# A change to a kernel

A Trainium2 kernel in raw Bass. Each change is traced through the code before it is run; then its result is given, and at the end why.

## The inputs

From the reference program:

~~~python
D_MODEL = 2048
BATCH = 1
SEQ = 512
DEPTH = 1
DEC_BATCH = 8
DEC_SEQ = 16
PAST_LEN = 256
CHUNK = 64
D_MIX = D_MODEL
D_A = D_MIX // 2
D_B = D_MIX - D_A
A_HEADS = 4
A_DV = D_A // A_HEADS
A_DQK = A_DV // 2
QK_W = 2 * A_HEADS * A_DQK
CONV_W = 4
B_GROUP = 16
B_GROUPS = D_B // B_GROUP
B_STATE = 64
D_FF = -(-8 * D_MODEL // (3 * 256)) * 256
N_IN = QK_W + 2 * D_A + 2 * A_HEADS + D_B
EPS = 1e-6
kernel_name = 'hymba_mlstm_s5_stream_step'
~~~

The reference program's inputs, by name, type and shape:

~~~text
x_prompt: float32 [1, 512, 2048]
x_sample: float32 [8, 16, 2048]
state_conv: float32 [1, 8, 3, 1024]
state_mlstm_c: float32 [1, 8, 4, 256, 128]
state_mlstm_n: float32 [1, 8, 4, 128]
state_mlstm_m: float32 [1, 8, 4]
state_s5_re: float32 [1, 8, 64, 64]
state_s5_im: float32 [1, 8, 64, 64]
g_pre_mix: float32 [1, 2048]
w_in: float32 [1, 2048, 4104]
w_conv: float32 [1, 4, 1024]
b_conv: float32 [1, 1024]
b_igate: float32 [1, 4]
b_fgate: float32 [1, 4]
g_mh: float32 [1, 1024]
s5_lam_re: float32 [1, 64, 64]
s5_lam_im: float32 [1, 64, 64]
s5_log_dt: float32 [1, 64]
s5_b_re: float32 [1, 64, 64, 16]
s5_b_im: float32 [1, 64, 64, 16]
s5_c_re: float32 [1, 64, 16, 64]
s5_c_im: float32 [1, 64, 16, 64]
s5_d: float32 [1, 1024]
w_glu: float32 [1, 1024, 1024]
b_glu: float32 [1, 1024]
w_out: float32 [1, 2048, 2048]
g_post_mix: float32 [1, 2048]
g_pre_ffn: float32 [1, 2048]
w_gate: float32 [1, 2048, 5632]
w_up: float32 [1, 2048, 5632]
w_down: float32 [1, 5632, 2048]
g_post_ffn: float32 [1, 2048]
~~~

## The kernel

This version passes the check below. Parts that the changes do not touch are left out, as marked.

~~~python
from contextlib import ExitStack
import numpy as np
import concourse.bass as bass
from concourse import mybir
from concourse.alu_op_type import AluOpType as ALU
F32 = mybir.dt.float32
F32R = mybir.dt.float32r
ACT = mybir.ActivationFunctionType
AX = mybir.AxisListType
P = 128
D = 2048
KT = D // P
SEQ, NB, DSEQ = 512, 8, 16
TT = (SEQ + NB * DSEQ) // P
T = TT * P
HALF = T // 2
SAMPLE = SEQ // P
H, DV, DQK = 4, 256, 128
# ... lines 19 to 21 left out
DB = D - DA
CONV = 4
HIST = CONV - 1
G, GI, NS = 64, 16, 64
PAIRS = G // 2
FR = P // GI
STEPS = T // FR
PSTEPS = SEQ // FR
BP = 4
BLOCKS = PAIRS // BP
DFF = 5632
FB = 512
NFB = DFF // FB
EPS = 1e-6
UNIT = 2048
U_S5, U_QK, U_V, U_OG = 0, 8, 16, 24
U_GLU, U_OUT, U_FFN = 32, 36, 52
# ... lines 39 to 46 left out
KB = 1024
# ... lines 48 to 51 left out
def build(nc, a, o):
    base = nc.sbuf_base + (-nc.sbuf_base) % 32
    CONST, RING, R1, R2 = 0, 7 * KB, 55 * KB, 135 * KB
    def at(name, shape, offset, dtype=F32):
        return nc.alloc_sbuf_tensor_at(name, shape, dtype, offset=base + offset)
    place = [CONST]
# ... lines 58 to 76 left out
    raw = [at(f"raw{s}", [P, UNIT], RING + 8 * KB * s) for s in range(2)]
    w_hi = [at(f"w_hi{s}", [P, UNIT], RING + 16 * KB + 8 * KB * s, F32R) for s in range(2)]
    w_lo = [at(f"w_lo{s}", [P, UNIT], RING + 32 * KB + 8 * KB * s, F32R) for s in range(2)]
    xt_hi = at("xt_hi", [P, KT, T], R1, F32R)
    xt_lo = at("xt_lo", [P, KT, T], R1 + 40 * KB, F32R)
# ... lines 82 to 88 stand in the diff
    dis = at("dis", [PAIRS, 16, P], R2 + 24 * KB)
    ldt = at("ldt", [PAIRS, 2, 2], R2 + 32 * KB)
    b_in = at("b_in", [P, 2, PAIRS, GI], R2 + 33 * KB)
# ... lines 92 to 107 left out
    u_in = at("u_in", [P, G, STEPS], R1)
    sst = at("sst", [P, 2, PAIRS, STEPS], R1 + 20 * KB)
    fin = at("fin", [P, 2, 1 + NB, PAIRS], R1 + 40 * KB)
    Q = R1 + 42 * KB + 256
    bpw = at("bpw", [P, 2, BP, P], Q)
    bwt = at("bwt", [P, 2, BP, P], Q + 4 * KB)
# ... lines 114 to 120 stand in the diff
    ctmp = at("ctmp", [P, BP, (FR + 1) * GI], Q + 32 * KB)
    btmp = at("btmp", [P, BP, P], Q + 34 * KB + 256)
    scan_tmp = at("scan_tmp", [P, 2, 2, PAIRS], Q + 36 * KB + 256)
# ... lines 124 to 146 left out
    z_hi = at("z_hi", [P, 8, T], R2, F32R)
    z_lo = at("z_lo", [P, 8, T], R2 + 20 * KB, F32R)
# ... lines 149 to 152 left out
    sq_out = at("sq_out", [P, DV], R2 + 71 * KB)
# ... lines 154 to 160 stand in the diff
    h_hi = at("h_hi", [P, 4, T], R2 + 40 * KB, F32R)
# ... lines 162 to 169 stand in the diff
    y_dram = dram("y_dram", (DB, T))
# ... lines 171 to 174 left out
    x_dram = dram("x_dram", (T, D))
    with ExitStack() as ctx:
        psum = ctx.enter_context(nc.psum_tensor("psum", [P, 8, 512], F32))
        def sem(name):
            return ctx.enter_context(nc.semaphore(name))
        raw_loaded = [sem(f"raw_loaded{s}") for s in range(2)]
# ... lines 181 to 187 stand in the diff
        tr_done, tr_hi, tr_lo = sem("tr_done"), sem("tr_hi"), sem("tr_lo")
# ... lines 189 to 196 left out
        tok_evac = sem("tok_evac")
# ... lines 198 to 208 left out
        v_done, v_evac = sem("v_done"), sem("v_evac")
# ... lines 210 to 216 stand in the diff
        arg_done, s_done, gb_done, kt_done = (
# ... lines 218 to 220 left out
        num_done, num_evac, dc_done, ct_ready = (
            sem("num_done"), sem("num_evac"), sem("dc_done"), sem("ct_ready"))
        h_stored = [sem(f"h_stored{s}") for s in range(2)]
        c0_loaded = [sem(f"c0_loaded{s}") for s in range(2)]
        c0_stored = [sem(f"c0_stored{s}") for s in range(2)]
        ctr_done, cts_ready, un_done, c_new = (
# ... lines 227 to 245 stand in the diff
            return a["x_sample"].rearrange("b t d -> (b t) d")
        w_in, w_glu, w_out = a["w_in"][0], a["w_glu"][0], a["w_out"][0]
        w_gate, w_up, w_down = a["w_gate"][0], a["w_up"][0], a["w_down"][0]
        def cols_of(w, col, width=P):
            return w[:, bass.ds(col, width)].rearrange("(k p) n -> p k n", p=P)
# ... lines 251 to 256 left out
        def output_powers(eng, after, k):
# ... lines 258 to 261 left out
            dst = [cpw[k % 2][:, r, :, :].rearrange("p q (k i) -> p q k i", i=GI) for r in range(2)]
            tmp = ctmp[:].rearrange("p q (k i) -> p q k i", i=GI)
            eng.tensor_tensor(dst[0], lr, cr, ALU.mult)
            after(eng.tensor_tensor(tmp, li, ci, ALU.mult))
            after(eng.tensor_tensor(dst[0], dst[0], tmp, ALU.add))
# ... lines 267 to 288 stand in the diff
                for j in range(2):
                    load(2 * i + j, j, cols_of(w_in, 2 * P * i + (COL_U + P * j)), KT)
            with sp.Fori(0, 4) as i:
# ... lines 292 to 301 left out
            sp.wait_ge(pe_done, 5 * U_GLU)
# ... lines 303 to 318 left out
                                 ).then_inc(c0_loaded[h % 2], 16)
# ... lines 320 to 328 stand in the diff
            load_c0(1)
            sp.wait_ge(tail_stored, 32)
            load_toep(0)
            load_toep(1)
            for h in range(H):
                sp.wait_ge(c_new, 4 * (h + 1))
                for v in range(2):
                    sp.dma_start(head_state(o["c_s"], h, v), c0n[h % 2][:, v, :, :]
                                 ).then_inc(c0_stored[h % 2], 16)
# ... lines 338 to 343 stand in the diff
                    sp.dma_start(
# ... lines 345 to 363 stand in the diff
                sp.dma_start(og_in[:].rearrange("p h v -> p (h v)"), og_dram[rows, :]).then_inc(oa_loaded, 16)
# ... lines 365 to 376 left out
            with sp.Fori(1, 4) as i:
                for j in range(4):
                    load(4 * i + (U_OUT + j), j % 2, rows_of(w_out, 4 * P * j, 512 * i), 4)
            for s in range(2):
# ... lines 381 to 393 stand in the diff
                load(U_FFN + 8 + j, j % 2, rows_of(w_down, 0, 512 * j), 4)
            with sp.Fori(1, NFB) as i:
                for j in range(4):
                    load(12 * i + (U_FFN + 2 * j), 0, cols_of(w_gate, FB * i + P * j), KT)
                    load(12 * i + (U_FFN + 2 * j + 1), 1, cols_of(w_up, FB * i + P * j), KT)
                for j in range(4):
# ... lines 400 to 412 stand in the diff
            PARTS = ((0, 0), (0, 1), (1, 0))
            def transpose_rows(src, first):
                for q in range(4):
                    n = first + q
                    if n >= 4:
                        pe.wait_ge(tr_lo, n - 3)
                    for k in range(4):
                        m = pe.transpose(psum[:, q, P * k:P * (k + 1)],
                                         src[:, P * (4 * q + k):P * (4 * q + k + 1)], ident[:])
                    m.then_inc(tr_done, 1)
# ... lines 423 to 435 left out
            def row_unit(slot, rows, k0, first, last):
                w = (w_hi[slot], w_lo[slot])
                for t in range(TT):
                    for k in range(4):
                        for wp, rp in PARTS:
                            m = pe.matmul(psum[:, t, :], rows[rp][:, k0 + k, P * t:P * (t + 1)],
                                          w[wp][:, 512 * k:512 * (k + 1)],
                                          start=(first and k == 0 and wp == 0 and rp == 0),
                                          stop=(last and k == 3 and wp == 1))
# ... lines 445 to 450 stand in the diff
                             rows_in[:, P * c:P * (c + 1)], ident[0:NROWS, 0:NROWS])
            pe.transpose(psum[:, 4, 320:320 + NB * H], n_in[:], ident[0:NB * H, 0:NB * H]
                         ).then_inc(small_tr, 1)
            for r in range(2):
                for k in range(8):
                    for g in range(2):
                        m = pe.matmul(psum[64 * g:64 * g + 64, 5 + r, 64 * k:64 * (k + 1)], cn[:, r, k, :],
# ... lines 458 to 466 stand in the diff
                channel_unit(j, 2 * j, xt).then_inc(pe_done, 5)
            with pe.Fori(1, 4) as i:
                for j in range(2):
                    pe.wait_ge(lo_ready, 2 * i + (j + 1))
                    pe.wait_ge(bank_free, 2 * i + (j - 1))
                    channel_unit(j, 2 * j, xt).then_inc(pe_done, 5)
# ... lines 473 to 554 left out
            for t in range(TT):
# ... lines 556 to 600 left out
                for h in range(H):
# ... lines 602 to 629 left out
                    if h:
                        pe.wait_ge(ct_ready, H * t + h)
                    pe.matmul(psum[:, 7, NB * h:NB * (h + 1)], ksb[:, h, :],
                              dt[:, h, DSEQ - 1::DSEQ], start=True, stop=True).then_inc(nn_done, 1)
            pe.wait_ge(ct_ready, H * TT)
# ... lines 635 to 648 left out
# ... lines 649 to 655 stand in the diff
                for q in range(BP):
# ... lines 657 to 663 stand in the diff
                                          sst[states, r, BP * k + q, :], start=False, stop=(r == 1))
# ... lines 665 to 675 left out
            pe.wait_ge(z_lo_ready, 8)
            pe.wait_ge(y_evac, 2 * BLOCKS)
            pe.wait_ge(fin_ev, 5)
            for j in range(4):
                pe.wait_ge(lo_ready, U_GLU + j + 1)
# ... lines 681 to 699 left out
            with pe.Fori(0, NFB) as i:
# ... lines 701 to 710 left out
                for j in range(4):
                    pe.wait_ge(lo_ready, 12 * i + (U_FFN + 8 + j + 1))
                    w = (w_hi[j % 2], w_lo[j % 2])
                    for t in range(TT):
# ... lines 715 to 732 left out
                        m.then_inc(pe_done, 1)
        @block.scalar
        def _(act):
            chained = [0]
            def after(ins):
                chained[0] += 1
                ins.then_inc(act_chain, 1)
                act.wait_ge(act_chain, chained[0])
            def split(half, s):
                act.wait_ge(raw_loaded[s], 16 * half + 16)
                act.wait_ge(pe_done, 10 * half + (5 * s - 5))
# ... lines 744 to 750 stand in the diff
                act.dma_start(dst, src).then_inc(small_loaded, 16)
# ... lines 752 to 765 left out
# ... lines 766 to 774 stand in the diff
                act.activation(stat[:, 2, n:n + 1], stat[:, 1, n:n + 1], ACT.Sqrt).then_inc(root_ready, 1)
            def tile_hi(dst, t, first):
                for q in range(4):
                    act.wait_ge(tr_done, first + q + 1)
# ... lines 779 to 790 stand in the diff
                           ACT.Copy).then_inc(small_ev, 1)
            act.wait_ge(small_tr, 2)
            act.wait_ge(normed, TT)
            act.activation(c0t[:, 0, :, :].rearrange("p a i -> p (a i)"), psum[:, 5, :],
                           ACT.Copy).then_inc(u_stored[1], 16)
            act.activation(c0t[:, 1, :, :].rearrange("p a i -> p (a i)"), psum[:, 6, :],
                           ACT.Copy, scale=-1.0).then_inc(small_ev, 1)
            act.wait_ge(gate_w_ready, 1)
            act.activation(gate_w_hi[:], gate_win[:], ACT.Copy).then_inc(dis_act, 1)
# ... lines 800 to 804 left out
            with act.Fori(0, 4) as i:
                for j in range(2):
                    act.wait_ge(pe_done, 10 * i + (5 * j + 5))
# ... lines 808 to 912 left out
            for t in range(TT):
# ... lines 914 to 927 left out
                for h in range(H):
# ... lines 929 to 935 left out
                    act.activation(hraw[t % 2][:, h, :], psum[:, 4 + h % 2, 0:VA1], ACT.Copy).then_inc(num_evac, 1)
                act.wait_ge(num_evac, H * (t + 1))
                act.dma_start(oa_dram[P * t:P * (t + 1), :],
                              hraw[t % 2][:].rearrange("p h v -> p (h v)")).then_inc(h_stored[t % 2], 16)
            act.wait_ge(fin_ev, 2)
            act.dma_start(o["c_p"][0, 0].rearrange("h (v p) d -> p (h v) d", v=2), cp_out[:]).then_inc(out_stored, 16)
            act.dma_start(o["n_p"][0, 0], np_out[:]).then_inc(out_stored, 16)
            act.wait_ge(fin_tr, 3)
            act.activation(ns_out[:], psum[0:NB * H, 6, P:2 * P], ACT.Copy).then_inc(fin_ev, 1)
            act.wait_ge(fin_tr, 4)
            act.activation(s5p_out[:].rearrange("a r p -> a (r p)"), psum[0:PAIRS, 0, 0:2 * P],
                           ACT.Copy).then_inc(fin_ev, 1)
            act.wait_ge(fin_tr, 5)
            act.activation(s5_io[:].rearrange("x r q p -> x (r q p)"), psum[:, 1, :],
                           ACT.Copy).then_inc(fin_ev, 1)
            act.wait_ge(fin_ev, 5)
            act.dma_start(o["n_s"][0].rearrange("b h d -> (b h) d"), ns_out[:]).then_inc(out_stored, 16)
            for r in range(2):
                act.dma_start(o[("s5re_p", "s5im_p")[r]][0, 0].rearrange("(a g) p -> a (g p)", g=2),
# ... lines 955 to 960 stand in the diff
                if k >= 2:
                    act.wait_ge(y_stored[k % 2], 16 * FR * (k // 2))
                for g in range(2):
# ... lines 964 to 978 stand in the diff
# ... lines 979 to 994 left out
            for j in range(4):
                for c in range(2):
                    n = 2 * j + c
                    act.wait_ge(pe_done, 5 * (U_GLU + j) + 2 + 3 * c)
# ... lines 999 to 1001 left out
                    act.activation(ot_hi[:, 8 + n, :], ob[:], ACT.Copy).then_inc(ob_hi, 1)
# ... lines 1003 to 1025 stand in the diff
                    bank = 4 * (p % 2)
                    if j < 8 and j % 2 == 0:
                        act.wait_ge(pe_done, 60 * i + (5 * (U_FFN + j) + 5))
# ... lines 1029 to 1032 left out
                    elif j < 8:
                        for h in range(2):
                            act.wait_ge(hid_ready, 8 * i + (2 * p + h + 1))
                            if p == 0 and h == 0:
                                act.wait_ge(pe_done, 60 * i + 5 * U_FFN)
                            act.activation(h_hi[:, p, HALF * h:HALF * (h + 1)], hid[:, h, :],
                                           ACT.Copy).then_inc(h_hi_ready, 1)
                    if not (last and j >= 10):
                        split(6 * i + ((U_FFN + 2 + j) // 2), j % 2)
# ... lines 1042 to 1050 stand in the diff
            def after(ins):
                chained[0] += 1
                ins.then_inc(dve_chain, 1)
                dve.wait_ge(dve_chain, chained[0])
            def split(n, s):
                dve.wait_ge(hi_ready, n + 1)
                dve.tensor_tensor(w_lo[s][:], raw[s][:], w_hi[s][:].bitcast(F32),
                                  ALU.subtract).then_inc(lo_ready, 1)
            def rms_factor(n):
                dve.wait_ge(ssq_ready, n + 1)
                dve.tensor_scalar(stat[:, 1, n:n + 1], stat[:, 0, n:n + 1], 1.0 / D, EPS, ALU.mult,
                                  ALU.add).then_inc(mean_ready, 1)
                dve.wait_ge(root_ready, n + 1)
                after(dve.reciprocal(stat[:, 3, n:n + 1], stat[:, 2, n:n + 1]))
                return stat[:, 3, n:n + 1]
            def tile_lo(hi, lo, t, first):
                for q in range(4):
                    dve.wait_ge(tr_hi, first + q + 1)
# ... lines 1069 to 1083 stand in the diff
                m = dve.tensor_copy(gate_win[:, 32 * g:32 * g + GP * KT].rearrange("p (k c) -> p k c", c=GP)[:, :, 0:4],
# ... lines 1085 to 1087 left out
            dve.tensor_tensor(gate_w_lo[:], gate_win[:], gate_w_hi[:].bitcast(F32),
                              ALU.subtract).then_inc(gate_w_ready, 1)
# ... lines 1090 to 1137 left out
            with dve.Fori(0, 4) as i:
                for j in range(2):
# ... lines 1140 to 1156 left out
                    for tap in range(CONV):
                        w = vec[:, tap:tap + 1]
                        for part in range(2):
                            if part == 0:
                                src, dst = buf[:, tap:tap + SEQ], conv_acc[:, 0:SEQ]
                            else:
                                src = streams(buf)[:, :, tap:tap + DSEQ]
                                dst = conv_acc[:, SEQ:].rearrange("p (b s) -> p b s", b=NB)
# ... lines 1165 to 1230 left out
            for k in range(BLOCKS):
# ... lines 1232 to 1242 left out
                dst = [bpw[:, r, :, :].rearrange("p q (k i) -> p q k i", k=FR) for r in range(2)]
# ... lines 1244 to 1260 left out
            for t in range(TT):
# ... lines 1262 to 1287 left out
                for h in range(H):
# ... lines 1289 to 1298 left out
                    for v2 in range(2):
                        for q in range(2):
                            dve.wait_ge(un_done, 4 * h + 2 * v2 + q + 1)
                            for b in range(4 * q, 4 * q + 4):
                                c0 = c0n[h % 2][:, v2, b, :]
                                m = dve.scalar_tensor_tensor(out=c0, in0=c0, scalar=decay[:, h, b:b + 1],
                                                             in1=psum[:, 2 * v2 + q, P * (b % 4):P * (b % 4 + 1)],
                                                             op0=ALU.mult, op1=ALU.add)
                            m.then_inc(c_new, 1)
                    after(dve.tensor_tensor(n_new[:, :, h], n0[:, :, h], decay[:, h, :], ALU.mult))
# ... lines 1309 to 1325 stand in the diff
                den = oa[:, :, DV]
# ... lines 1327 to 1333 left out
                dve.tensor_scalar(mean, mean, 1.0 / DV, EPS, ALU.mult, ALU.add).then_inc(oa_mean, 1)
# ... lines 1335 to 1351 left out
            for j in range(4):
                for c in range(2):
# ... lines 1354 to 1366 left out
                    dve.tensor_tensor(ot_lo[:, 8 + n, :], ob[:], ot_hi[:, 8 + n, :].bitcast(F32),
                                      ALU.subtract).then_inc(ob_lo, 1)
# ... lines 1369 to 1388 stand in the diff
                    bank = 4 * (p % 2)
                    if j < 8 and j % 2:
                        dve.wait_ge(pe_done, 60 * i + (5 * (U_FFN + j) + 5))
# ... lines 1392 to 1397 left out
                        for h in range(2):
                            dve.wait_ge(h_hi_ready, 8 * i + (2 * p + h + 1))
                            cols = (slice(None), p, slice(HALF * h, HALF * (h + 1)))
                            dve.tensor_tensor(h_lo[cols], hid[:, h, :], h_hi[cols].bitcast(F32),
                                              ALU.subtract).then_inc(h_lo_ready, 1)
# ... lines 1403 to 1408 stand in the diff
                            bank = q % 8 if q < 16 else q - 12
                            cols = slice(512 * (j - 8), 512 * (j - 7))
                            dve.tensor_tensor(acc[:, t, cols], acc[:, t, cols], psum[:, bank, :],
# ... lines 1412 to 1428 stand in the diff
            def after(ins):
                chained[0] += 1
                ins.then_inc(pool_chain, 1)
                pool.wait_ge(pool_chain, chained[0])
# ... lines 1433 to 1472 left out
            pool.wait_ge(v_evac, BLOCKS)
            pool.wait_ge(s5_state_in, 2)
            def advance(dst, state, tmp, done):
# ... lines 1476 to 1481 left out
                pool.tensor_tensor(dst, dst, tmp[0], ALU.add).then_inc(scan_step, 1)
                pool.wait_ge(scan_step, done + 3)
                pool.tensor_tensor(dst, dst, tmp[1], ALU.add).then_inc(scan_step, 1)
# ... lines 1485 to 1490 left out
# ... lines 1491 to 1498 stand in the diff
        "s5_d", "w_glu", "b_glu", "w_out", "g_post_mix", "g_pre_ffn", "w_gate", "w_up", "w_down",
# ... lines 1500 to 1519 left out
~~~

## The check

Each version is built for the chip and then run in the instruction-level simulator with its race detector on. The run must end, and the outputs must be finite and agree with the reference within bounds. A version can fail by a data race, a semaphore race, a deadlock, NaN or inf, wrong values, a read of memory that it has not written, or a refusal by the build. The simulator fills memory that was never written with NaN and refuses most reads of bytes that still belong to an earlier tile.

## Change 1, to the kernel above

~~~diff
--- before.py
+++ after.py
@@ -82,7 +82,8 @@
     qk = at("qk", [P, 8, T], R2)
     junk = at("junk", [P, D], R2)
     va = at("va", [P, TT, H, VA1], R2 + 20 * KB)
-    xrow = [at(f"xrow{s}", [P, D], R2 + (41 + 8 * s) * KB) for s in range(2)]
+    xrow = [at(f"xrow{s}", [P, D], place) for s, place in
+            enumerate((R2 + 41 * KB, R2 + 49 * KB, RING + 32 * KB, RING + 40 * KB))]
     gbc = at("gbc", [P, D], R2 + 57 * KB)
     cn = at("cn", [P, 2, 8, NS], R2 + 67 * KB + 512)
     rows_in = at("rows_in", [NROWS, QK], R2 + 20 * KB)
@@ -114,7 +115,7 @@
     cpw = [at(f"cpw{s}", [P, 2, BP, (FR + 1) * GI], Q + 8 * KB + 4608 * s) for s in range(2)]
     kpad = at("kpad", [P, 15 * GI], Q + 17 * KB)
     bdiag = at("bdiag", [P, 2, BP, 2 * GI], Q + 18 * KB)
-    toep = [at(f"toep{s}", [P, 8, P], Q + 19 * KB + 4 * KB * s) for s in range(2)]
+    toep = [at(f"toep{s}", [P, 8, P], Q + place * KB) for s, place in enumerate((19, 23, 0, 4))]
     tail_out = at("tail_out", [27, QK], Q + 19 * KB)
     y_out = [at(f"y_out{s}", [P, BP, 2, STEPS], Q + 27 * KB + 2560 * s) for s in range(2)]
     stream_tmp = [at(f"stream_tmp{s}", [P, 2, PAIRS, NB], Q + 27 * KB + 2560 * s) for s in range(2)]
@@ -154,7 +155,8 @@
     mix = at("mix", [P, TT, D], R2)
     g_post = at("g_post", [P, D], R2 + 40 * KB)
     g_ffn = at("g_ffn", [P, D], R2 + 48 * KB)
-    xres = [at(f"xres{s}", [P, D], R2 + (56 + 8 * s) * KB) for s in range(2)]
+    xres = [at(f"xres{s}", [P, D], place) for s, place in
+            enumerate((R2 + 56 * KB, R2 + 64 * KB, RING + 32 * KB, RING + 40 * KB))]
     ht_hi = at("ht_hi", [P, KT, T], R1, F32R)
     ht_lo = at("ht_lo", [P, KT, T], R1 + 40 * KB, F32R)
     acc = at("acc", [P, TT, D], R2)
@@ -162,8 +164,8 @@
     h_lo = at("h_lo", [P, 4, T], R2 + 50 * KB, F32R)
     sg = at("sg", [P, 2, HALF], R2 + 60 * KB)
     hid = at("hid", [P, 2, HALF], R2 + 62 * KB + 512)
-    g_last = at("g_last", [P, D], R1 + 16 * KB)
-    xlast = [at(f"xlast{s}", [P, D], R1 + 8 * s * KB) for s in range(2)]
+    g_last = at("g_last", [P, D], R1 + 40 * KB)
+    xlast = [at(f"xlast{t}", [P, D], R1 + 8 * t * KB) for t in range(TT)]
     def dram(name, shape):
         return nc.dram_tensor(name, shape, F32, kind="Internal").ap()
     u_dram = dram("u_dram", (DB, T))
@@ -181,7 +183,7 @@
         hi_ready, lo_ready = sem("hi_ready"), sem("lo_ready")
         pe_done = sem("pe_done")
         const_ready = sem("const_ready")
-        x_loaded = [sem(f"x_loaded{s}") for s in range(2)]
+        x_loaded = [sem(f"x_loaded{s}") for s in range(4)]
         g_loaded, small_loaded = sem("g_loaded"), sem("small_loaded")
         ssq_ready, mean_ready, root_ready = sem("ssq_ready"), sem("mean_ready"), sem("root_ready")
         normed = sem("normed")
@@ -210,7 +212,7 @@
         cpw_ready, bdiag_ready = sem("cpw_ready"), sem("bdiag_ready")
         k_done, k_ready, k_stored = sem("k_done"), sem("k_ready"), sem("k_stored")
         scan_step, scan_done = sem("scan_step"), sem("scan_done")
-        toep_loaded = [sem(f"toep_loaded{s}") for s in range(2)]
+        toep_loaded = [sem(f"toep_loaded{s}") for s in range(4)]
         y_done, y_evac = sem("y_done"), sem("y_evac")
         y_stored = [sem(f"y_stored{s}") for s in range(2)]
         sel_ready, em_done, em_ready = sem("sel_ready"), sem("em_done"), sem("em_ready")
@@ -227,19 +229,21 @@
             sem("ctr_done"), sem("cts_ready"), sem("un_done"), sem("c_new"))
         qgm_ready, kwall_ready, nn_done = sem("qgm_ready"), sem("kwall_ready"), sem("nn_done")
         fin_tr, fin_ev, out_stored = sem("fin_tr"), sem("fin_ev"), sem("out_stored")
-        y_loaded, z_ready, z_hi_ready, z_lo_ready = (
-            sem("y_loaded"), sem("z_ready"), sem("z_hi_ready"), sem("z_lo_ready"))
+        z_loaded, z_ready, z_hi_ready, z_lo_ready = (
+            [sem(f"z_loaded{s}") for s in range(2)], sem("z_ready"), sem("z_hi_ready"), sem("z_lo_ready"))
         oa_loaded, oa_sums, oa_mean, oa_root, oa_ready = (
             sem("oa_loaded"), sem("oa_sums"), sem("oa_mean"), sem("oa_root"), sem("oa_ready"))
         oat_done, oat_hi, oat_lo = sem("oat_done"), sem("oat_hi"), sem("oat_lo")
         gate_ready, ob_first, ob_ready, ob_hi, ob_lo = (
             sem("gate_ready"), sem("ob_first"), sem("ob_ready"), sem("ob_hi"), sem("ob_lo"))
-        gp_loaded, xr_loaded = sem("gp_loaded"), [sem(f"xr_loaded{s}") for s in range(2)]
-        xr_ready, xr_stored = sem("xr_ready"), [sem(f"xr_stored{s}") for s in range(2)]
+        gp_loaded, xr_loaded = sem("gp_loaded"), [sem(f"xr_loaded{s}") for s in range(4)]
+        mix_normed, xr_ready, xr_stored = (
+            sem("mix_normed"), sem("xr_ready"), [sem(f"xr_stored{s}") for s in range(4)])
         acc_zero, sg_ready, hid_ready, h_hi_ready, h_lo_ready = (
             sem("acc_zero"), sem("sg_ready"), sem("hid_ready"), sem("h_hi_ready"), sem("h_lo_ready"))
-        last_loaded = [sem(f"last_loaded{s}") for s in range(2)]
-        y_ready, res_stored = sem("y_ready"), sem("res_stored")
+        last_loaded = [sem(f"last_loaded{t}") for t in range(TT)]
+        ff_normed, y_ready = sem("ff_normed"), [sem(f"y_ready{t}") for t in range(TT)]
+        res_stored = sem("res_stored")
         def step_slices(tile):
             if tile < SAMPLE:
                 return a["x_prompt"][0, P * tile:P * (tile + 1), :]
@@ -267,22 +271,29 @@
             eng.tensor_tensor(dst[1], lr, ci, ALU.mult)
             after(eng.tensor_tensor(tmp, li, cr, ALU.mult))
             return eng.tensor_tensor(dst[1], dst[1], tmp, ALU.subtract)
+        PIPE = [(stage, k - lag) for k in range(TT + 2) for stage, lag in (("sums", 0), ("split", 1))
+                if 0 <= k - lag < TT]
+        PIPE2 = [(stage, k - lag) for k in range(TT + 2)
+                 for stage, lag in (("mix", 0), ("hidden", 1), ("split", 2)) if 0 <= k - lag < TT]
         s5_c = {0: a["s5_c_re"], 1: a["s5_c_im"]}
         s5_b = {0: a["s5_b_re"], 1: a["s5_b_im"]}
         s5_state = {0: a["state_s5_re"], 1: a["state_s5_im"]}
+        ON_POOL = (0, 2)
         N_SMALL = 18
         block = ctx.enter_context(nc.Block())
         OUT_SMALL = 9
         def store_y(sp, t):
             dst = (o["y_prompt"][0, P * t:P * (t + 1), :] if t < SAMPLE else
                    o["y_sample"].rearrange("b t d -> (b t) d"))
-            sp.wait_ge(y_ready, t + 1)
-            sp.dma_start(dst, xlast[t % 2][:]).then_inc(res_stored, 16)
+            sp.wait_ge(y_ready[t], 1)
+            sp.dma_start(dst, xlast[t][:]).then_inc(res_stored, 16)
         @block.sync
         def _(sp):
             def load(n, s, src, k):
                 sp.wait_ge(lo_ready, n - 1)
                 sp.dma_start(as_unit(raw[s], k), src).then_inc(raw_loaded[s], 16)
+            for t in (1, 3):
+                sp.dma_start(xrow[t][:], step_slices(t)).then_inc(x_loaded[t], 16)
             for s in range(2):
                 sp.dma_start(as_unit(raw[s], KT), cols_of(w_in, COL_U + P * s)).then_inc(raw_loaded[s], 16)
             with sp.Fori(1, 4) as i:
@@ -320,9 +331,9 @@
             def load_toep(k):
                 sp.wait_ge(k_stored, 16 * (k + 1))
                 for r in range(FR):
-                    sp.dma_start(toep[k % 2][GI * r:GI * (r + 1), :, :],
+                    sp.dma_start(toep[k % 4][GI * r:GI * (r + 1), :, :],
                                  k_dram[k].rearrange("(g j) c -> j g c", j=GI)[:, :, GI * r:GI * r + P]
-                                 ).then_inc(toep_loaded[k % 2], 16)
+                                 ).then_inc(toep_loaded[k % 4], 16)
             sp.wait_ge(v_done, BLOCKS)
             sp.wait_ge(row_act, 3)
             load_c0(0)
@@ -338,6 +349,20 @@
                 if h + 2 < H:
                     sp.wait_ge(c0_stored[h % 2], 32)
                     load_c0(h + 2)
+            sp.wait_ge(ct_ready, H * TT)
+            for s in range(2):
+                sp.wait_ge(c0_stored[s], 64)
+                sp.wait_ge(h_stored[s], 16 * (3 - s))
+            load_toep(2)
+            load_toep(3)
+            sp.wait_ge(out_stored, 16 * OUT_SMALL)
+            for j in range(2):
+                load(U_GLU + j, j, cols_of(w_glu, 256 * j, 256), 8)
+            def load_z(k):
+                sp.wait_ge(y_stored[k % 2], 16 * FR * (k // 2 + 1))
+                if k >= 2:
+                    sp.wait_ge(z_loaded[k % 2], 16 * (k // 2))
+                sp.dma_start(z[:, k, :], y_dram[P * k:P * (k + 1), :]).then_inc(z_loaded[k % 2], 16)
             for k in range(BLOCKS):
                 sp.wait_ge(y_evac, 2 * k + 2)
                 for t in range(FR):
@@ -345,19 +370,13 @@
                         y_dram[P * k:P * (k + 1), STEPS * t:STEPS * (t + 1)].rearrange("(g i) c -> i g c", i=GI),
                         y_out[k % 2][GI * t:GI * (t + 1), :, :, :].rearrange("i q g c -> i (q g) c")
                     ).then_inc(y_stored[k % 2], 16)
-                if k + 2 < BLOCKS:
+                if k + 4 < BLOCKS:
                     sp.wait_ge(y_done, k + 1)
-                    load_toep(k + 2)
-            sp.wait_ge(ct_ready, H * TT)
-            for s in range(2):
-                sp.wait_ge(c0_stored[s], 64)
-                sp.wait_ge(h_stored[s], 16 * (3 - s))
-                sp.wait_ge(y_stored[s], 16 * FR * BLOCKS // 2)
-            sp.wait_ge(out_stored, 16 * OUT_SMALL)
+                    load_toep(k + 4)
+                if k:
+                    load_z(k - 1)
+            load_z(BLOCKS - 1)
             sp.wait_ge(cpw_ready, 2 * BLOCKS)
-            sp.dma_start(z[:], y_dram.rearrange("(k p) n -> p k n", p=P)).then_inc(y_loaded, 16)
-            for j in range(2):
-                load(U_GLU + j, j, cols_of(w_glu, 256 * j, 256), 8)
             def load_oa(t):
                 rows = slice(P * t, P * (t + 1))
                 sp.dma_start(oa[:].rearrange("p h v -> p (h v)"), oa_dram[rows, :]).then_inc(oa_loaded, 16)
@@ -381,13 +400,20 @@
                 sp.dma_start((g_post, g_ffn)[s][:], a[("g_post_mix", "g_pre_ffn")[s]].broadcast_to((P, D))
                              ).then_inc(gp_loaded, 16)
             for t in range(TT):
-                if t >= 2:
-                    sp.wait_ge(normed, TT + t - 1)
-                    sp.wait_ge(xr_stored[t % 2], 16 * (t // 2))
-                sp.dma_start(xres[t % 2][:], step_slices(t)).then_inc(xr_loaded[t % 2], 16)
-                if t == 0:
+                if t == 2:
                     load(U_FFN, 0, cols_of(w_gate, 0), KT)
                     load(U_FFN + 1, 1, cols_of(w_up, 0), KT)
+                if t == 2:
+                    sp.wait_ge(pe_done, 5 * U_FFN)
+                if t < 4:
+                    sp.dma_start(xres[t][:], step_slices(t)).then_inc(xr_loaded[t], 16)
+            for t in range(TT):
+                sp.wait_ge(xr_ready, t + 1)
+                sp.dma_start(x_dram[P * t:P * (t + 1), :], xres[t % 4][:]).then_inc(xr_stored[t % 4], 16)
+                if t == 0:
+                    sp.wait_ge(normed, TT + 1)
+                    sp.wait_ge(xr_stored[0], 16)
+                    sp.dma_start(xres[0][:], step_slices(4)).then_inc(xr_loaded[0], 16)
             for j in range(2, 8):
                 load(U_FFN + j, j % 2, cols_of((w_gate, w_up)[j % 2], P * (j // 2)), KT)
             for j in range(4):
@@ -400,13 +426,12 @@
                     load(12 * i + (U_FFN + 8 + j), j % 2, rows_of(w_down, FB * i, 512 * j), 4)
             sp.wait_ge(pe_done, 5 * (N_UNITS - 4))
             sp.dma_start(g_last[:], a["g_post_ffn"].broadcast_to((P, D))).then_inc(gp_loaded, 16)
+            for s in range(4):
+                sp.wait_ge(xr_stored[s], 32 if s == 0 else 16)
             for t in range(TT):
-                if t >= 2:
-                    sp.wait_ge(res_stored, 16 * (t - 1))
-                sp.dma_start(xlast[t % 2][:], x_dram[P * t:P * (t + 1), :]).then_inc(last_loaded[t % 2], 16)
-                if t >= 1:
-                    store_y(sp, t - 1)
-            store_y(sp, TT - 1)
+                sp.dma_start(xlast[t][:], x_dram[P * t:P * (t + 1), :]).then_inc(last_loaded[t], 16)
+            for t in range(TT):
+                store_y(sp, t)
             sp.wait_ge(res_stored, 16 * TT)
         @block.tensor
         def _(pe):
@@ -445,6 +470,9 @@
                     m.then_inc(pe_done, 1)
             xt = (xt_hi, xt_lo)
             pe.wait_ge(const_ready, 3)
+            for t in range(TT):
+                pe.wait_ge(normed, t + 1)
+                transpose_rows(xrow[t % 4], 4 * t)
             pe.wait_ge(small_loaded, 16 * N_SMALL)
             for c in range(8):
                 pe.transpose(psum[:, 4, NROWS * c:NROWS * (c + 1)],
@@ -458,9 +486,6 @@
                                       ident[:].rearrange("p (a g i) -> p g a i", g=2, i=GI)[:, g],
                                       start=True, stop=True)
             m.then_inc(small_tr, 1)
-            for t in range(TT):
-                pe.wait_ge(normed, t + 1)
-                transpose_rows(xrow[t % 2], 4 * t)
             pe.wait_ge(tr_lo, 4 * TT)
             for j in range(2):
                 pe.wait_ge(lo_ready, j + 1)
@@ -649,7 +674,7 @@
             pe.wait_ge(num_evac, H * TT)
             for k in range(BLOCKS):
                 pe.wait_ge(cpw_ready, BLOCKS + k + 1)
-                pe.wait_ge(toep_loaded[k % 2], 16 * FR * (k // 2 + 1))
+                pe.wait_ge(toep_loaded[k % 4], 16 * FR * (k // 4 + 1))
                 banks = (2, 3) if k % 2 else (4, 5)
                 if k >= 2:
                     pe.wait_ge(y_evac, 2 * (k - 1))
@@ -657,7 +682,7 @@
                     for g in range(2):
                         out = psum[:, banks[g], STEPS * q:STEPS * (q + 1)]
                         states = slice(64 * g, 64 * g + 64)
-                        pe.matmul(out, toep[k % 2][:, 2 * q + g, :], u_in[:, 2 * (BP * k + q) + g, :],
+                        pe.matmul(out, toep[k % 4][:, 2 * q + g, :], u_in[:, 2 * (BP * k + q) + g, :],
                                   start=True, stop=False)
                         for r in range(2):
                             m = pe.matmul(out, cpw[k % 2][states, r, q, GI:],
@@ -744,7 +769,7 @@
                 act.activation(w_hi[s][:], raw[s][:], ACT.Copy).then_inc(hi_ready, 1)
             act.dma_start(xrow[0][:], step_slices(0)).then_inc(x_loaded[0], 16)
             act.dma_start(gbc[:], a["g_pre_mix"].broadcast_to((P, D))).then_inc(g_loaded, 16)
-            act.dma_start(xrow[1][:], step_slices(1)).then_inc(x_loaded[1], 16)
+            act.dma_start(xrow[2][:], step_slices(2)).then_inc(x_loaded[2], 16)
             n_small = [0]
             def small(dst, src):
                 n_small[0] += 1
@@ -766,9 +791,6 @@
             small(n_in[:], a["state_mlstm_n"][0].rearrange("b h d -> (b h) d"))
             small(gate_w[:], cols_of(w_in, COL_GATE, 8))
             assert n_small[0] == N_SMALL, n_small
-            for s in range(2):
-                act.wait_ge(raw_loaded[s], 16)
-                act.activation(w_hi[s][:], raw[s][:], ACT.Copy).then_inc(hi_ready, 1)
             def rms_sums(n, src, scratch):
                 act.activation(scratch, src, ACT.Square, accum_out=stat[:, 0, n:n + 1]).then_inc(ssq_ready, 1)
                 act.wait_ge(mean_ready, n + 1)
@@ -779,12 +801,17 @@
                     act.activation(dst[:, 4 * q:4 * q + 4, P * t:P * (t + 1)],
                                    psum[:, q, :].rearrange("p (k n) -> p k n", k=4),
                                    ACT.Copy).then_inc(tr_hi, 1)
-            for t in range(TT):
-                act.wait_ge(x_loaded[t % 2], 16 * (t // 2 + 1))
-                rms_sums(t, xrow[t % 2][:], junk[:])
+            for stage, t in PIPE:
+                if stage == "sums":
+                    act.wait_ge(x_loaded[t % 4], 16 * (t // 4 + 1))
+                    rms_sums(t, xrow[t % 4][:], junk[:])
+                    continue
                 tile_hi(xt_hi, t, 4 * t)
-                if t + 2 < TT:
-                    act.dma_start(xrow[t % 2][:], step_slices(t + 2)).then_inc(x_loaded[t % 2], 16)
+                if t == 0:
+                    act.dma_start(xrow[0][:], step_slices(4)).then_inc(x_loaded[0], 16)
+                if t in (2, 3):
+                    act.wait_ge(raw_loaded[t - 2], 16)
+                    act.activation(w_hi[t - 2][:], raw[t - 2][:], ACT.Copy).then_inc(hi_ready, 1)
             act.wait_ge(small_tr, 1)
             act.activation(chan[:].rearrange("p c r -> p (c r)"), psum[:, 4, 0:8 * NROWS], ACT.Copy)
             act.activation(n0[:].rearrange("p b h -> p (b h)"), psum[:, 4, 320:320 + NB * H],
@@ -955,6 +982,13 @@
                               s5p_out[:, r, :]).then_inc(out_stored, 16)
                 act.dma_start(o[("s5re_s", "s5im_s")[r]][0].rearrange("b (a g) p -> (b a) (g p)", g=2)
                               .rearrange("(q x) p -> x q p", q=2), s5_io[:, r, :, :]).then_inc(out_stored, 16)
+            def z_part(c):
+                if 0 <= c < BLOCKS:
+                    act.wait_ge(z_loaded[c % 2], 16 * (c // 2 + 1))
+                    act.activation(z[:, c, :], z[:, c, :], ACT.Gelu_apprx_tanh).then_inc(z_ready, 1)
+                if c >= 1:
+                    act.wait_ge(z_ready, c)
+                    act.activation(z_hi[:, c - 1, :], z[:, c - 1, :], ACT.Copy).then_inc(z_hi_ready, 1)
             for k in range(BLOCKS):
                 banks = (2, 3) if k % 2 else (4, 5)
                 act.wait_ge(y_done, k + 1)
@@ -964,15 +998,12 @@
                     act.activation(y_out[k % 2][:, :, g, :],
                                    psum[:, banks[g], 0:BP * STEPS].rearrange("p (q c) -> p q c", q=BP),
                                    ACT.Copy).then_inc(y_evac, 1)
-            act.wait_ge(y_loaded, 16)
-            for c in range(8):
-                act.activation(z[:, c, :], z[:, c, :], ACT.Gelu_apprx_tanh).then_inc(z_ready, 1)
-            for c in range(8):
-                act.wait_ge(z_ready, c + 1)
-                act.activation(z_hi[:, c, :], z[:, c, :], ACT.Copy).then_inc(z_hi_ready, 1)
-            for j in range(2):
-                act.wait_ge(raw_loaded[j], 16 * (U_GLU // 2 + 1))
-                act.activation(w_hi[j][:], raw[j][:], ACT.Copy).then_inc(hi_ready, 1)
+                if k < 2:
+                    act.wait_ge(raw_loaded[k], 16 * (U_GLU // 2 + 1))
+                    act.activation(w_hi[k][:], raw[k][:], ACT.Copy).then_inc(hi_ready, 1)
+                z_part(k - 3)
+            for c in range(BLOCKS - 3, BLOCKS + 1):
+                z_part(c)
             def mlstm_tile(t):
                 act.wait_ge(oa_loaded, 32 * (t + 1))
                 for h in range(H):
@@ -1003,23 +1034,33 @@
                 split((U_GLU + 2 + j) // 2, j % 2)
                 mlstm_tile(j)
             mlstm_tile(TT - 1)
-            with act.Fori(0, 4) as i:
+            def out_chunk(i, last=False):
                 for j in range(4):
                     if j == 3:
                         for t in range(TT):
                             act.wait_ge(pe_done, 20 * i + (5 * (U_OUT + 3) + t + 1))
                             act.activation(mix[:, t, bass.ds(512 * i, 512)], psum[:, t, :],
                                            ACT.Copy).then_inc(tok_evac, 1)
-                    split(2 * i + (U_OUT // 2 + 1 + j // 2), j % 2)
+                    if not (last and j >= 2):
+                        split(2 * i + (U_OUT // 2 + 1 + j // 2), j % 2)
+            with act.Fori(0, 3) as i:
+                out_chunk(i)
+            out_chunk(3, last=True)
             act.wait_ge(tok_evac, 40)
-            for t in range(TT):
-                rms_sums(TT + 2 * t, mix[:, t, :], psum[:, 4:8, :])
-                act.wait_ge(xr_ready, t + 1)
-                rms_sums(TT + 2 * t + 1, xres[t % 2][:], psum[:, 4:8, :])
-                act.dma_start(x_dram[P * t:P * (t + 1), :], xres[t % 2][:]).then_inc(xr_stored[t % 2], 16)
-                tile_hi(ht_hi, t, 4 * TT + 4 * t)
+            n = TT
+            for stage, t in PIPE2:
+                if stage == "mix":
+                    rms_sums(n, mix[:, t, :], psum[:, 4:8, :])
+                elif stage == "hidden":
+                    act.wait_ge(xr_ready, t + 1)
+                    rms_sums(n, xres[t % 4][:], psum[:, 4:8, :])
+                else:
+                    tile_hi(ht_hi, t, 4 * TT + 4 * t)
+                    if t >= 3:
+                        split(U_FFN // 2, t - 3)
+                n += stage != "split"
             for s in range(2):
-                act.wait_ge(xr_stored[s], 16 * (3 - s))
+                act.wait_ge(xr_stored[s], 16 * (2 - s))
             def ffn_block(i, last=False):
                 for j in range(12):
                     p = j // 2
@@ -1042,9 +1083,9 @@
             with act.Fori(0, NFB - 1) as i:
                 ffn_block(i)
             ffn_block(NFB - 1, last=True)
-            act.wait_ge(tok_evac, 40 + 20 * NFB)
             for t in range(TT):
-                rms_sums(3 * TT + t, acc[:, t, :], psum[:, 4:8, :])
+                act.wait_ge(tok_evac, 40 + 20 * NFB - TT + t + 1)
+                rms_sums(3 * TT + t, acc[:, t, :], psum[:, 0:4, :])
         @block.vector
         def _(dve):
             chained = [0]
@@ -1069,15 +1110,17 @@
                     cols = (slice(None), slice(4 * q, 4 * q + 4), slice(P * t, P * (t + 1)))
                     dve.tensor_tensor(lo[cols], psum[:, q, :].rearrange("p (k n) -> p k n", k=4),
                                       hi[cols].bitcast(F32), ALU.subtract).then_inc(tr_lo, 1)
-            for s in range(2):
-                split(s, s)
-            for t in range(TT):
-                f = rms_factor(t)
-                if t == 0:
-                    dve.wait_ge(g_loaded, 16)
-                dve.scalar_tensor_tensor(out=xrow[t % 2][:], in0=xrow[t % 2][:], scalar=f, in1=gbc[:],
-                                         op0=ALU.mult, op1=ALU.mult).then_inc(normed, 1)
+            for stage, t in PIPE:
+                if stage == "sums":
+                    f = rms_factor(t)
+                    if t == 0:
+                        dve.wait_ge(g_loaded, 16)
+                    dve.scalar_tensor_tensor(out=xrow[t % 4][:], in0=xrow[t % 4][:], scalar=f, in1=gbc[:],
+                                             op0=ALU.mult, op1=ALU.mult).then_inc(normed, 1)
+                    continue
                 tile_lo(xt_hi, xt_lo, t, 4 * t)
+                if t in (2, 3):
+                    split(t - 2, t - 2)
             after(dve.memset(gate_win[:], 0.0))
             dve.wait_ge(small_loaded, 16 * N_SMALL)
             for g in range(2):
@@ -1309,17 +1352,21 @@
                     dve.wait_ge(nn_done, h + 1)
                     dve.tensor_tensor(n_new[:, :, h], n_new[:, :, h], psum[:, 7, NB * h:NB * (h + 1)],
                                       ALU.add).then_inc(ct_ready, 1)
+            def z_lo_part(c):
+                dve.wait_ge(z_hi_ready, c + 1)
+                dve.tensor_tensor(z_lo[:, c, :], z[:, c, :], z_hi[:, c, :].bitcast(F32),
+                                  ALU.subtract).then_inc(z_lo_ready, 1)
             for k in range(BLOCKS):
                 if k >= 2:
                     dve.wait_ge(y_done, k - 1)
                 dve.wait_ge(cpw_ready, BLOCKS + k)
                 output_powers(dve, after, k).then_inc(cpw_ready, 1)
-            for c in range(8):
-                dve.wait_ge(z_hi_ready, c + 1)
-                dve.tensor_tensor(z_lo[:, c, :], z[:, c, :], z_hi[:, c, :].bitcast(F32),
-                                  ALU.subtract).then_inc(z_lo_ready, 1)
-            for j in range(2):
-                split(U_GLU + j, j)
+                if k in (3, 4):
+                    split(U_GLU + k - 3, k - 3)
+                if k >= 5:
+                    z_lo_part(k - 5)
+            for c in range(BLOCKS - 5, BLOCKS):
+                z_lo_part(c)
             def mlstm_tile(t):
                 f = stat[:, 7, 4 * t:4 * t + 4]
                 mean = stat[:, 5, 4 * t:4 * t + 4]
@@ -1369,20 +1416,28 @@
                 split(U_GLU + 2 + j, j % 2)
                 mlstm_tile(j)
             mlstm_tile(TT - 1)
-            with dve.Fori(0, 4) as i:
+            with dve.Fori(0, 3) as i:
                 for j in range(4):
                     split(4 * i + (U_OUT + 2 + j), j % 2)
+            for j in range(2):
+                split(U_FFN - 2 + j, j)
             dve.wait_ge(gp_loaded, 32)
-            for t in range(TT):
-                f = rms_factor(TT + 2 * t)
-                after(dve.scalar_tensor_tensor(out=mix[:, t, :], in0=mix[:, t, :], scalar=f, in1=g_post[:],
-                                               op0=ALU.mult, op1=ALU.mult))
-                dve.wait_ge(xr_loaded[t % 2], 16 * (t // 2 + 1))
-                dve.tensor_tensor(xres[t % 2][:], xres[t % 2][:], mix[:, t, :], ALU.add).then_inc(xr_ready, 1)
-                f = rms_factor(TT + 2 * t + 1)
-                dve.scalar_tensor_tensor(out=mix[:, t, :], in0=xres[t % 2][:], scalar=f, in1=g_ffn[:],
-                                         op0=ALU.mult, op1=ALU.mult).then_inc(normed, 1)
-                tile_lo(ht_hi, ht_lo, t, 4 * TT + 4 * t)
+            n = TT
+            for stage, t in PIPE2:
+                if stage == "mix":
+                    f = rms_factor(n)
+                    dve.scalar_tensor_tensor(out=mix[:, t, :], in0=mix[:, t, :], scalar=f, in1=g_post[:],
+                                             op0=ALU.mult, op1=ALU.mult).then_inc(mix_normed, 1)
+                elif stage == "hidden":
+                    f = rms_factor(n)
+                    dve.scalar_tensor_tensor(out=mix[:, t, :], in0=xres[t % 4][:], scalar=f, in1=g_ffn[:],
+                                             op0=ALU.mult, op1=ALU.mult).then_inc(normed, 1)
+                else:
+                    tile_lo(ht_hi, ht_lo, t, 4 * TT + 4 * t)
+                    if t >= 3:
+                        dve.wait_ge(xr_stored[t - 1], 16)
+                        split(U_FFN + t - 3, t - 3)
+                n += stage != "split"
             def ffn_block(i, last=False):
                 for j in range(12):
                     p = j // 2
@@ -1403,6 +1458,8 @@
                     if j >= 8:
                         for t in range(TT):
                             q = TT * (j - 8) + t
+                            if last and j == 11 and t >= 2:
+                                finish(t - 2)
                             dve.wait_ge(pe_done, 60 * i + (5 * (U_FFN + j) + t + 1))
                             if q == 0:
                                 dve.wait_ge(tok_evac, 20 * i + 40)
@@ -1412,17 +1469,24 @@
                                               ALU.add).then_inc(tok_evac, 1)
                     if not (last and j >= 10):
                         split(12 * i + (U_FFN + 2 + j), j % 2)
+            def finish(t):
+                f = rms_factor(3 * TT + t)
+                if t == 0:
+                    dve.wait_ge(gp_loaded, 48)
+                m = dve.scalar_tensor_tensor(out=acc[:, t, :], in0=acc[:, t, :], scalar=f, in1=g_last[:],
+                                             op0=ALU.mult, op1=ALU.mult)
+                if t in ON_POOL:
+                    m.then_inc(ff_normed, 1)
+                    return
+                after(m)
+                dve.wait_ge(last_loaded[t], 16)
+                dve.tensor_tensor(xlast[t][:], xlast[t][:], acc[:, t, :], ALU.add).then_inc(y_ready[t], 1)
             dve.wait_ge(acc_zero, 1)
             with dve.Fori(0, NFB - 1) as i:
                 ffn_block(i)
             ffn_block(NFB - 1, last=True)
-            dve.wait_ge(gp_loaded, 48)
-            for t in range(TT):
-                f = rms_factor(3 * TT + t)
-                after(dve.scalar_tensor_tensor(out=acc[:, t, :], in0=acc[:, t, :], scalar=f, in1=g_last[:],
-                                               op0=ALU.mult, op1=ALU.mult))
-                dve.wait_ge(last_loaded[t % 2], 16 * (t // 2 + 1))
-                dve.tensor_tensor(xlast[t % 2][:], xlast[t % 2][:], acc[:, t, :], ALU.add).then_inc(y_ready, 1)
+            for t in range(TT - 2, TT):
+                finish(t)
         @block.gpsimd
         def _(pool):
             chained = [0]
@@ -1491,8 +1555,16 @@
             advance(fin[:, :, 1:, :].rearrange("p r b a -> p r a b"), sst[:, :, :, PSTEPS + 1::2], many,
                     4 * PSTEPS + 4)
             pool.memset(scan_tmp[:, 0, 0, 0:1], 0.0).then_inc(scan_done, 1)
+            for t in range(TT):
+                pool.wait_ge(mix_normed, t + 1)
+                pool.wait_ge(xr_loaded[t % 4], 16 * (t // 4 + 1))
+                pool.tensor_tensor(xres[t % 4][:], xres[t % 4][:], mix[:, t, :], ALU.add).then_inc(xr_ready, 1)
             pool.wait_ge(tr_done, 8 * TT)
             pool.memset(acc[:].rearrange("p t d -> p (t d)"), 0.0).then_inc(acc_zero, 1)
+            for n, t in enumerate(ON_POOL):
+                pool.wait_ge(ff_normed, n + 1)
+                pool.wait_ge(last_loaded[t], 16)
+                pool.tensor_tensor(xlast[t][:], xlast[t][:], acc[:, t, :], ALU.add).then_inc(y_ready[t], 1)
 _INS = ["x_prompt", "x_sample", "state_conv", "state_mlstm_c", "state_mlstm_n", "state_mlstm_m",
         "state_s5_re", "state_s5_im", "g_pre_mix", "w_in", "w_conv", "b_conv", "b_igate", "b_fgate",
         "g_mh", "s5_lam_re", "s5_lam_im", "s5_log_dt", "s5_b_re", "s5_b_im", "s5_c_re", "s5_c_im",
~~~

### Trace

1. The diff in order:
- xrow and xres grow to four slots, slots 2 and 3 at RING+32 KB and RING+40 KB. toep gains Q+0 and Q+4 KB. g_last moves to R1+40 KB and xlast gets five slots.
- Semaphores follow: x_loaded, toep_loaded, xr_loaded and xr_stored by four, z_loaded by two, last_loaded and y_ready per tile. mix_normed and ff_normed are new.
- The ACT and DVE head is pipelined by PIPE. The small transposes go behind the row transposes.
- toep prefetch, GLU weight loads and z loads move into or ahead of the y loop. Gelu and the z split follow block by block.
- Units 52 and 53 are split inside PIPE2. Residual adds move to Pool and x_dram stores to SP.
- The final norm overlaps the last down unit, with scratch in psum banks 0 to 3.

2. Names. The comprehensions use `place`, also an outer list. A comprehension variable is local, so the outer list stays. `finish` is defined after `ffn_block` but before its first call. Closed.

3. Does xrow[2] or xrow[3] collide with w_lo? w_lo[0] is RING+32 KB, the same 8 KB as xrow[2]. DVE runs `split(t - 2, t - 2)` after tile_lo(2), which waits `tr_hi` up to 12. ACT raised that after `tr_done` 12, so PE has read xrow[2] and DVE has normalised it. Tile 3 does the same for w_lo[1]. ACT writes w_hi at RING+16 and +24 KB, free of both. hi_ready and lo_ready reach 2 as before.

4. xrow[0] is reloaded with tile 4 after tile_hi(0), hence after tr_done 4. Its wait is x_loaded[0] at 32. PIPE gives sums 0; sums 1, split 0; up to split 4, the same list on both engines. PE waits `tr_lo` n-3 before reusing a bank. The small transposes use banks 4 to 6 and are consumed after the tiles. No cycle.

5. toep slots. BLOCKS = 8. toep[2] is bpw's 4 KB and toep[3] is bwt's. SP has passed `v_done` 8, then ct_ready 20, c0_stored 64 and h_stored. Block k waits toep_loaded[k%4] at 128*(k//4+1): 128 for k=0 to 3, 256 for k=4 to 7. Reload k+4 waits y_done k+1. Other overlays of Q+0 to 8 KB are left out.

6. z loads. In iteration k SP issues load_z(k-1), which waits y_stored[(k-1)%2] at 128*((k-1)//2+1). Stores of block k+1, the same parity, are not yet issued, so the count is exact. Each further load on a z_loaded slot waits for the former. ACT's Gelu of c waits 16*(c//2+1). Closed.

7. Can the y loop deadlock? At k=3 ACT runs z_part(0), loaded in SP's iteration 1. DVE's z_lo_part(k-5) needs z_hi_ready k-4, made at the end of ACT iteration k-1. That needs y_done k, hence output_powers(k-1), already issued. DVE's split(32, 0) at k=3 needs hi_ready 33, made by ACT at k=0 from raw_loaded[0] 272. SP issued that load before the loop, after out_stored 144, whose printed ACT stores precede the ACT loop. z_part for c=5 to 8 finishes eight Gelus and eight copies. No cycle.

8. The wait `cpw_ready, 2 * BLOCKS` used to stand before the z and GLU loads and now stands after them. Could z, raw, w_hi or z_hi cover an input of output_powers? z_hi and z_lo lie in R2+0 to 40 KB, where qk and va were live through mLSTM, so tables surviving to this loop are not there. The positions of z and of the tables are left out; the printed lines show no overlap.

9. The unit splits. out_chunk(3) omits halves for j=2, 3: half 26, units 52 and 53. DVE's loop covers 38 to 49, then 50 and 51. The deferred splits come at t=3 and 4 in both lists. load(52) waits lo_ready 51 and load(53) waits 52, both met by units 50 and 51 beforehand.

10. xres[2] and xres[3] overlay w_lo. SP loads them after pe_done 260, when all output units are read. DVE rewrites w_lo[0] after xr_stored[2] 16 and w_lo[1] after xr_stored[3] 16. ACT's squares and DVE's own reads precede. xres[1] loses the lo_ready 51 and 52 waits and may cover sq_out at R2+71 KB. The last output load already waited lo_ready 50, so DVE is past mlstm_tile(4), which consumed those sums.

11. Pool's add reads mix[t] after mix_normed t+1. DVE's overwrite of mix[t] follows ssq_ready, which ACT raises only after xr_ready t+1. Tile 4's load into xres[0] waits normed 6 and xr_stored[0] 16; the add waits xr_loaded[0] 32. n runs 5 to 14 in identical order on ACT and DVE. Pool's memset waits tr_done 40. Both operands are SBUF, legal for Pool.

12. h_hi, h_lo, sg and hid cover xres[0] and xres[1]. ACT waits xr_stored at `16 * (2 - s)`: 32 and 16, exactly the stores on those slots. DVE's h_lo follows h_hi_ready. Closed.

13. xlast[0..4] fill R1 to R1+40 KB, ht_hi, and g_last lies on ht_lo. SP waits pe_done for all but the four down units, which read only h_hi, h_lo, w_hi and w_lo. Closed.

14. PSUM at the tail. Unit j=11 has q=15 to 19 in banks 7, 4, 5, 6, 7. ACT waits tok_evac 256+t; q=15 yields 40+220-4=256. Its scratch is banks 0 to 3, last evacuated at q=11. The Trainium skill's PSUM page makes two engines in one bank and quadrant an error; the sets are disjoint. finish(0) stands before q=17 and needs only q=15; finish(1) needs q=16 and finish(2) q=17. No cycle.

15. Pool takes tiles 0 and 2 at ff_normed 1 and 2, DVE takes 1, 3 and 4. Each y_ready[t] has one producer, so completion order across engines cannot mix tiles. gp_loaded 48 is the full sum of three loads.

16. Weighing: no printed line leads to a fault. The riskiest new access is the early z and GLU load beside output_powers, whose old guard moved and whose addresses are partly unseen. The riskiest fully printed one, xres over w_lo, is closed by `dve.wait_ge(xr_stored[t - 1], 16)`. The forecast is a pass, with a race on an unseen overlay as the main alternative.

Verdict before the run: it passes the check (chance of passing: 73 in 100).

### Result

The version passed the check.

## Why change 1 passed

A near version failed with a semaphore race:

~~~text
SemaphoreRace: Activation (I-5629) waits for semaphore $206 z_loaded >= 16, which can be met by SP (I-424) (incremented it to 16) and also by SP (I-445) (incremented it to 32): on hardware the wait may pass after either.
~~~

From that version to this one:

~~~diff
--- before.py
+++ after.py
@@ -231,5 +231,5 @@
         fin_tr, fin_ev, out_stored = sem("fin_tr"), sem("fin_ev"), sem("out_stored")
         z_loaded, z_ready, z_hi_ready, z_lo_ready = (
-            sem("z_loaded"), sem("z_ready"), sem("z_hi_ready"), sem("z_lo_ready"))
+            [sem(f"z_loaded{s}") for s in range(2)], sem("z_ready"), sem("z_hi_ready"), sem("z_lo_ready"))
         oa_loaded, oa_sums, oa_mean, oa_root, oa_ready = (
             sem("oa_loaded"), sem("oa_sums"), sem("oa_mean"), sem("oa_root"), sem("oa_ready"))
@@ -361,5 +361,7 @@
             def load_z(k):
                 sp.wait_ge(y_stored[k % 2], 16 * FR * (k // 2 + 1))
-                sp.dma_start(z[:, k, :], y_dram[P * k:P * (k + 1), :]).then_inc(z_loaded, 16)
+                if k >= 2:
+                    sp.wait_ge(z_loaded[k % 2], 16 * (k // 2))
+                sp.dma_start(z[:, k, :], y_dram[P * k:P * (k + 1), :]).then_inc(z_loaded[k % 2], 16)
             for k in range(BLOCKS):
                 sp.wait_ge(y_evac, 2 * k + 2)
@@ -983,5 +985,5 @@
             def z_part(c):
                 if 0 <= c < BLOCKS:
-                    act.wait_ge(z_loaded, 16 * (c + 1))
+                    act.wait_ge(z_loaded[c % 2], 16 * (c // 2 + 1))
                     act.activation(z[:, c, :], z[:, c, :], ACT.Gelu_apprx_tanh).then_inc(z_ready, 1)
                 if c >= 1:
~~~

The easiest place to break was the per-block z load, which lets several DMAs be in flight at once. In the near version every `load_z` raised one `z_loaded`, and nothing separated one load's increment from the next. ACT's wait for c=0, `16 * (c + 1)` = 16, could be met by SP I-424, which took it to 16, or by I-445, which took it to 32. By the reading of the code, these are likely two `load_z` calls; the message gives only ids and values.

Here the loads alternate over two semaphores. `load_z(0)` raises `z_loaded[0]` and `load_z(1)` raises `z_loaded[1]`. Before `load_z(2)`, SP runs `sp.wait_ge(z_loaded[k % 2], 16 * (k // 2))`, which is slot 0 at 16, and before `load_z(7)` it waits for slot 1 at 48. ACT waits for c=0 at 16 on slot 0, for c=1 at 16 on slot 1 and for c=7 at 64 on slot 1. Each value therefore stands for one load.

The rule is in the message. The Trainium skill's DMA page gives the chip's side of it: of two DMAs in flight on one semaphore, the later one's engine increments can fill the earlier one's count. Harm to the near version on a chip is not run.

The source of each load is guarded as well. `load_z(k)` waits for `y_stored[k % 2]` at `16 * FR * (k // 2 + 1)`, before block k+2's stores are issued.

The trace in hindsight. Step 6 decided it: it named the y_stored count, which the near version also had, and the wait between loads of one slot, which the near version lacked.

Step 12 is false in "h_hi, h_lo, sg and hid cover xres[0] and xres[1]". h_hi is 10 KB at R2+40 KB, ends at R2+50 KB and touches neither slot, since xres[0] starts at R2+56 KB. h_lo, sg and hid overlap xres[0], and only hid reaches xres[1], up to R2+65 KB. The waits it quotes, 32 and 16, are right.

Steps 5 and 8 rested on left-out addresses. The pass settles for this check that no overlay there raced.

To carry over. When one bulk DMA is cut into several loads on one semaphore and a consumer waits for less than their full sum, check that its wait value can be met by one set of loads only: either a semaphore per load in flight, or a wait on the earlier count before the next load on that semaphore, or that next load ordered after the consumer's wait.
